# Moving the seven-product up-projection blocks of the FFN to even positions, one more of them, and emitting the input sums sooner

A Trainium2 kernel in Tile, reviewed for correctness before it was run.

## The reference

~~~python
import math
import jax, jax.numpy as jnp
from jax import lax
import numpy as np
D_MODEL = 1024
BATCH = 1
SEQ = 512
DEPTH = 2
HEAD_DIM = 64
BLOCK_Q = 128
NORM_EPS = 1e-6
MLA_HEADS = 8
MLA_Q_RANK = 256
MLA_KV_RANK = 128
MLA_NOPE = 64
MLA_ROPE = 32
MLA_V = 64
ROPE_BASE = 10000.0
DIFF_HEADS = 4
DIFF_QK = 64
DIFF_V = 2 * DIFF_QK
DIL_CONFIGS = ((128, 1), (512, 4), (2048, 16))
DIL_GROUPS = len(DIL_CONFIGS)
DIL_HEADS_PER_GROUP = 4
SB_HEADS = 4
D_FF = 2816
CONV_WIDTH = 3
EVEN_SPLITS = (MLA_Q_RANK, MLA_KV_RANK, MLA_ROPE,
               DIFF_HEADS * 2 * DIFF_QK, DIFF_HEADS * 2 * DIFF_QK, DIFF_HEADS * DIFF_V)
EVEN_IN = sum(EVEN_SPLITS)
EVEN_OUT = MLA_HEADS * MLA_V + DIFF_HEADS * DIFF_V
DIL_QKV = DIL_GROUPS * DIL_HEADS_PER_GROUP * HEAD_DIM
SB_QKV = SB_HEADS * HEAD_DIM
ODD_SPLITS = (DIL_QKV, DIL_QKV, DIL_QKV, SB_QKV, SB_QKV, SB_QKV)
ODD_IN = sum(ODD_SPLITS)
ODD_OUT = DIL_HEADS_PER_GROUP * HEAD_DIM + SB_QKV
N_EVEN = (DEPTH + 1) // 2
N_ODD = DEPTH // 2
kernel_name = "hybrid_mla_diff_dilated_stickbreak_convffn"
def rms_norm(x, g):
    xf = x.astype(jnp.float32)
    y = xf * lax.rsqrt(jnp.mean(xf * xf, axis=-1, keepdims=True) + NORM_EPS)
    return (y * g.astype(jnp.float32)).astype(x.dtype)
def alibi_slopes(n):
    return jnp.asarray(2.0 ** (-8.0 * np.arange(1, n + 1) / n), dtype=jnp.float32)
def split_cols(p, sizes):
    return jnp.split(p, np.cumsum(sizes)[:-1].tolist(), axis=-1)
def rope(x, pos):
    half = x.shape[-1] // 2
    inv = ROPE_BASE ** (-jnp.arange(half, dtype=jnp.float32) / half)
    ang = pos.astype(jnp.float32)[:, None] * inv
    cos, sin = jnp.cos(ang), jnp.sin(ang)
    xf = x.astype(jnp.float32)
    x1, x2 = xf[..., :half], xf[..., half:]
    return jnp.concatenate([x1 * cos - x2 * sin, x2 * cos + x1 * sin], axis=-1).astype(x.dtype)
def to_blocks(t):
    b, h, s, d = t.shape
    return t.reshape(b, h, s // BLOCK_Q, BLOCK_Q, d).transpose(2, 0, 1, 3, 4)
def from_blocks(t):
    nb, b, h, bq, d = t.shape
    return t.transpose(1, 2, 0, 3, 4).reshape(b, h, nb * bq, d)
def heads_first(t, n_heads):
    b, s, _ = t.shape
    return t.reshape(b, s, n_heads, -1).transpose(0, 2, 1, 3)
def heads_last(t):
    b, h, s, d = t.shape
    return t.transpose(0, 2, 1, 3).reshape(b, s, h * d)
def mla_attention(q_nope, q_rope, k_nope, k_rope, v):
    s_len = v.shape[2]
    scale = (MLA_NOPE + MLA_ROPE) ** -0.5
    kpos = jnp.arange(s_len)
    def block(args):
        i, qn, qr = args
        qpos = i * BLOCK_Q + jnp.arange(BLOCK_Q)
        s = (jnp.einsum('bhqd,bhkd->bhqk', qn, k_nope)
             + jnp.einsum('bhqr,bkr->bhqk', qr, k_rope)).astype(jnp.float32) * scale
        s = jnp.where(kpos[None, :] <= qpos[:, None], s, -jnp.inf)
        p = jax.nn.softmax(s, axis=-1)
        return jnp.einsum('bhqk,bhkd->bhqd', p.astype(v.dtype), v)
    out = lax.map(block, (jnp.arange(s_len // BLOCK_Q), to_blocks(q_nope), to_blocks(q_rope)))
    return from_blocks(out)
def diff_attention(q1, q2, k1, k2, v, lam, slopes):
    s_len = v.shape[2]
    scale = DIFF_QK ** -0.5
    kpos = jnp.arange(s_len)
    def block(args):
        i, a1, a2 = args
        qpos = i * BLOCK_Q + jnp.arange(BLOCK_Q)
        dist = (qpos[:, None] - kpos[None, :]).astype(jnp.float32)
        causal = dist >= 0
        bias = -slopes[:, None, None] * dist
        def probs(qb, kf):
            s = jnp.einsum('bhqd,bhkd->bhqk', qb, kf).astype(jnp.float32) * scale + bias
            return jax.nn.softmax(jnp.where(causal, s, -jnp.inf), axis=-1)
        p = probs(a1, k1) - lam * probs(a2, k2)
        return jnp.einsum('bhqk,bhkd->bhqd', p.astype(v.dtype), v)
    out = lax.map(block, (jnp.arange(s_len // BLOCK_Q), to_blocks(q1), to_blocks(q2)))
    return from_blocks(out)
def dilated_attention(q, k, v, slopes):
    b, g_n, hg, s_len, d = q.shape
    nb = s_len // BLOCK_Q
    scale = d ** -0.5
    qb = q.reshape(b, g_n, hg, nb, BLOCK_Q, d).transpose(3, 0, 1, 2, 4, 5)
    padded = []
    for g, (w, dil) in enumerate(DIL_CONFIGS):
        pad = ((0, 0), (0, 0), (w, 0), (0, 0))
        padded.append((jnp.pad(k[:, g], pad), jnp.pad(v[:, g], pad)))
    def block(args):
        i, qblk = args
        qpos = i * BLOCK_Q + jnp.arange(BLOCK_Q)
        outs, lses = [], []
        for g, (w, dil) in enumerate(DIL_CONFIGS):
            steps = np.arange(w // dil + 1) * dil
            local = np.arange(BLOCK_Q)[:, None] + w - steps[None, :]
            kp, vp = padded[g]
            kb = lax.dynamic_slice_in_dim(kp, i * BLOCK_Q, BLOCK_Q + w, axis=2)
            vb = lax.dynamic_slice_in_dim(vp, i * BLOCK_Q, BLOCK_Q + w, axis=2)
            kg = kb[:, :, local]
            vg = vb[:, :, local]
            steps_f = jnp.asarray(steps, dtype=jnp.float32)
            s = (jnp.einsum('bhqd,bhqnd->bhqn', qblk[:, g], kg).astype(jnp.float32) * scale
                 - slopes[g][:, None, None] * steps_f[None, None, :])
            valid = (qpos[:, None] - jnp.asarray(steps)[None, :]) >= 0
            s = jnp.where(valid, s, -jnp.inf)
            m = jnp.max(s, axis=-1, keepdims=True)
            e = jnp.exp(s - m)
            den = jnp.sum(e, axis=-1, keepdims=True)
            o = jnp.einsum('bhqn,bhqnd->bhqd', (e / den).astype(v.dtype), vg)
            outs.append(o.astype(jnp.float32))
            lses.append((m + jnp.log(den))[..., 0])
        wts = jax.nn.softmax(jnp.stack(lses, axis=0), axis=0)
        o = jnp.einsum('gbhq,gbhqd->bhqd', wts, jnp.stack(outs, axis=0))
        return o.astype(v.dtype)
    out = lax.map(block, (jnp.arange(nb), qb))
    return from_blocks(out)
def stick_breaking_attention(q, k, v):
    s_len = v.shape[2]
    scale = q.shape[-1] ** -0.5
    kpos = jnp.arange(s_len)
    def block(args):
        i, qblk = args
        qpos = i * BLOCK_Q + jnp.arange(BLOCK_Q)
        strict = kpos[None, :] < qpos[:, None]
        z = jnp.einsum('bhqd,bhkd->bhqk', qblk, k).astype(jnp.float32) * scale
        log_beta = jax.nn.log_sigmoid(z)
        log_keep = jnp.where(strict, jax.nn.log_sigmoid(-z), 0.0)
        after = lax.cumsum(log_keep, axis=3, reverse=True) - log_keep
        a = jnp.where(strict, jnp.exp(log_beta + after), 0.0)
        return jnp.einsum('bhqk,bhkd->bhqd', a.astype(v.dtype), v)
    out = lax.map(block, (jnp.arange(s_len // BLOCK_Q), to_blocks(q)))
    return from_blocks(out)
def causal_dwconv(h, w, b):
    c = h.shape[-1]
    y = lax.conv_general_dilated(h, w[:, None, :].astype(h.dtype), (1,), [(CONV_WIDTH - 1, 0)],
                                 dimension_numbers=('NWC', 'WIO', 'NWC'), feature_group_count=c)
    return y + b
def conv_ffn(h, w_up, conv_w, conv_b, w_down):
    u = causal_dwconv(h @ w_up, conv_w, conv_b)
    gate, up = jnp.split(u, 2, axis=-1)
    return (jax.nn.silu(gate) * up) @ w_down
def even_mixer(h, w_in, cq_g, w_uq, ckv_g, w_ukv, lam_q1, lam_k1, lam_q2, lam_k2,
               subln_g, w_out, layer_idx):
    b, s_len, _ = h.shape
    c_q, c_kv, k_rope, dq, dk, dv = split_cols(h @ w_in, EVEN_SPLITS)
    pos = jnp.arange(s_len)
    q = heads_first(rms_norm(c_q, cq_g) @ w_uq, MLA_HEADS)
    q_nope, q_rope = q[..., :MLA_NOPE], rope(q[..., MLA_NOPE:], pos)
    kv = heads_first(rms_norm(c_kv, ckv_g) @ w_ukv, MLA_HEADS)
    k_nope, v_mla = kv[..., :MLA_NOPE], kv[..., MLA_NOPE:]
    o_mla = mla_attention(q_nope, q_rope, k_nope, rope(k_rope, pos), v_mla)
    dq = dq.reshape(b, s_len, DIFF_HEADS, 2, DIFF_QK).transpose(0, 2, 3, 1, 4)
    dk = dk.reshape(b, s_len, DIFF_HEADS, 2, DIFF_QK).transpose(0, 2, 3, 1, 4)
    dv = heads_first(dv, DIFF_HEADS)
    lam_init = 0.8 - 0.6 * math.exp(-0.3 * layer_idx)
    f32 = jnp.float32
    lam = (jnp.exp(jnp.sum(lam_q1.astype(f32) * lam_k1.astype(f32)))
           - jnp.exp(jnp.sum(lam_q2.astype(f32) * lam_k2.astype(f32))) + lam_init)
    o_diff = diff_attention(dq[:, :, 0], dq[:, :, 1], dk[:, :, 0], dk[:, :, 1], dv, lam,
                            alibi_slopes(DIFF_HEADS))
    o_diff = rms_norm(o_diff, subln_g) * (1.0 - lam_init)
    return jnp.concatenate([heads_last(o_mla), heads_last(o_diff)], axis=-1) @ w_out
def odd_mixer(h, w_in, w_out):
    b, s_len, _ = h.shape
    cq, ck, cv, sq, sk, sv = split_cols(h @ w_in, ODD_SPLITS)
    def groups(t):
        return t.reshape(b, s_len, DIL_GROUPS, DIL_HEADS_PER_GROUP, HEAD_DIM).transpose(0, 2, 3, 1, 4)
    slopes = alibi_slopes(DIL_GROUPS * DIL_HEADS_PER_GROUP).reshape(DIL_GROUPS, DIL_HEADS_PER_GROUP)
    o_dil = dilated_attention(groups(cq), groups(ck), groups(cv), slopes)
    o_sb = stick_breaking_attention(heads_first(sq, SB_HEADS), heads_first(sk, SB_HEADS),
                                    heads_first(sv, SB_HEADS))
    return jnp.concatenate([heads_last(o_dil), heads_last(o_sb)], axis=-1) @ w_out
def setup_inputs(seed: int = 0) -> dict:
    key = jax.random.key(seed)
    ks = iter(jax.random.split(key, 32))
    def nrm(shape, scale):
        return jax.random.normal(next(ks), shape, jnp.float32) * scale
    def gain(shape):
        return 1.0 + nrm(shape, 0.05)
    D = D_MODEL
    return {
        "x": nrm((BATCH, SEQ, D), 1.0),
        "ev_pre_g": gain((N_EVEN, D)),
        "ev_w_in": nrm((N_EVEN, D, EVEN_IN), D ** -0.5),
        "ev_cq_g": gain((N_EVEN, MLA_Q_RANK)),
        "ev_w_uq": nrm((N_EVEN, MLA_Q_RANK, MLA_HEADS * (MLA_NOPE + MLA_ROPE)), MLA_Q_RANK ** -0.5),
        "ev_ckv_g": gain((N_EVEN, MLA_KV_RANK)),
        "ev_w_ukv": nrm((N_EVEN, MLA_KV_RANK, MLA_HEADS * (MLA_NOPE + MLA_V)), MLA_KV_RANK ** -0.5),
        "ev_lam_q1": nrm((N_EVEN, DIFF_QK), 0.1),
        "ev_lam_k1": nrm((N_EVEN, DIFF_QK), 0.1),
        "ev_lam_q2": nrm((N_EVEN, DIFF_QK), 0.1),
        "ev_lam_k2": nrm((N_EVEN, DIFF_QK), 0.1),
        "ev_subln_g": gain((N_EVEN, DIFF_V)),
        "ev_w_out": nrm((N_EVEN, EVEN_OUT, D), EVEN_OUT ** -0.5),
        "ev_post_g": gain((N_EVEN, D)),
        "od_pre_g": gain((N_ODD, D)),
        "od_w_in": nrm((N_ODD, D, ODD_IN), D ** -0.5),
        "od_w_out": nrm((N_ODD, ODD_OUT, D), ODD_OUT ** -0.5),
        "od_post_g": gain((N_ODD, D)),
        "ffn_pre_g": gain((DEPTH, D)),
        "ffn_w_up": nrm((DEPTH, D, 2 * D_FF), D ** -0.5),
        "ffn_conv_w": nrm((DEPTH, CONV_WIDTH, 2 * D_FF), CONV_WIDTH ** -0.5),
        "ffn_conv_b": nrm((DEPTH, 2 * D_FF), 0.01),
        "ffn_w_down": nrm((DEPTH, D_FF, D), D_FF ** -0.5),
        "ffn_post_g": gain((DEPTH, D)),
    }
def reference(x, ev_pre_g, ev_w_in, ev_cq_g, ev_w_uq, ev_ckv_g, ev_w_ukv, ev_lam_q1, ev_lam_k1,
              ev_lam_q2, ev_lam_k2, ev_subln_g, ev_w_out, ev_post_g, od_pre_g, od_w_in, od_w_out,
              od_post_g, ffn_pre_g, ffn_w_up, ffn_conv_w, ffn_conv_b, ffn_w_down, ffn_post_g):
    for i in range(DEPTH):
        j = i // 2
        if i % 2 == 0:
            h = rms_norm(x, ev_pre_g[j])
            h = even_mixer(h, ev_w_in[j], ev_cq_g[j], ev_w_uq[j], ev_ckv_g[j], ev_w_ukv[j],
                           ev_lam_q1[j], ev_lam_k1[j], ev_lam_q2[j], ev_lam_k2[j],
                           ev_subln_g[j], ev_w_out[j], i)
            x = x + rms_norm(h, ev_post_g[j])
        else:
            h = rms_norm(x, od_pre_g[j])
            h = odd_mixer(h, od_w_in[j], od_w_out[j])
            x = x + rms_norm(h, od_post_g[j])
        h = conv_ffn(rms_norm(x, ffn_pre_g[i]), ffn_w_up[i], ffn_conv_w[i], ffn_conv_b[i], ffn_w_down[i])
        x = x + rms_norm(h, ffn_post_g[i])
    return x
_drawn_inputs = setup_inputs
def setup_inputs(seed=0):
    import zlib
    import numpy as np
    out = dict(_drawn_inputs(seed))
    spreads = {}
    factors = {'ev_cq_g': 7.048,
     'ev_ckv_g': 3.572,
     'ev_lam_q2': 15.49,
     'ev_lam_k2': 56.303,
     'ffn_conv_b': 4.863,
     'ev_lam_q1': 8.0,
     'ev_lam_k1': 8.0,
     'ev_subln_g': 4.455}
    for name, (base, spread) in spreads.items():
        noise = np.random.default_rng([zlib.crc32(name.encode()), seed]).standard_normal(out[name].shape)
        drawn = base * np.exp(spread * noise) if base else spread * noise
        out[name] = __import__('jax').numpy.asarray(drawn.astype(out[name].dtype))
    for name, factor in factors.items():
        out[name] = (out[name] * factor).astype(out[name].dtype)
    return out
~~~

## The kernel before

This version passed the check below.

Parts that the change does not touch are left out, as marked.

~~~python
import math
from contextlib import ExitStack
import numpy as np
import concourse.bass as bass
import concourse.tile as tile
from concourse import mybir
F32 = mybir.dt.float32
F32R = mybir.dt.float32r
BF16 = mybir.dt.bfloat16
AF = mybir.ActivationFunctionType
ALU = mybir.AluOpType
PSUM = bass.MemoryType.PSUM
SYNC = mybir.DependencyInfo(mybir.DependencyClass.Sync, mybir.DependencyReason.DATA)
P = 128
S = 512
D = 1024
NT = S // P
KD = D // P
EPS = 1e-6
BIG = 1e30
FF = 2816
NF = FF // P
HF = NF // 2
LAM_INIT = 0.8 - 0.6 * math.exp(0.0)
WARM = 14
TURN = 4
ORDER = (3, 2, 1, 0)
LATER = (0, 1, 2, 3, 4, 5, 6, 7, 10, 8, 9)
PAIRED = [f for k in range(HF) for f in (k, HF + k)]
TAIL = 4
SEVEN = (5, 7, 9, 11, 13)
class Weights:
    def __init__(self, nc, pool, units, depth, raw_pool=None):
        self.nc, self.pool, self.units, self.depth = nc, pool, units, depth
        self.raw_pool = raw_pool or pool
        self.raws, self.made, self.pos = [], [], 0
    def load(self):
        src, w = self.units[len(self.raws)]
        raw = self.raw_pool.tile([P, 1024], F32, tag="wraw", name="wraw", bufs=3)
        self.nc.sync.dma_start(raw[:, :w], src)
        self.raws.append(raw)
    def _emit(self):
        n = len(self.made)
        if callable(self.units[n]):
            self.raws.append(None)
            self.made.append(self.units[n]())
            return
        if len(self.raws) == n:
            self.load()
        w = self.units[n][1]
        raw, self.raws[n] = self.raws[n], None
        h, l = self.pair()
        self.split(h, l, raw, w)
        self.made.append((h, l))
    def pair(self):
        return (self.pool.tile([P, 1024], F32R, tag="wh", name="wh"),
                self.pool.tile([P, 1024], F32R, tag="wl", name="wl"))
    def split(self, h, l, raw, w):
        self.nc.scalar.copy(h[:, :w], raw[:, :w])
        self.nc.vector.tensor_tensor(l[:, :w], raw[:, :w], h[:, :w].bitcast(F32), ALU.subtract)
    def ahead(self, n):
        while len(self.made) < min(len(self.units), n):
            self._emit()
    def next(self):
        self.ahead(self.pos + self.depth)
        r = self.made[self.pos]
        self.made[self.pos] = None
        self.pos += 1
        return r
def trunk(tc, A, out):
    nc = tc.nc
    PE, ACT, DVE, POOL = nc.tensor, nc.scalar, nc.vector, nc.gpsimd
    with ExitStack() as top:
        cst = top.enter_context(tc.tile_pool(name="cst", bufs=1))
        glob = top.enter_context(tc.tile_pool(name="glob", bufs=1))
        wpool = top.enter_context(tc.tile_pool(name="wpool", bufs=5))
        chp = top.enter_context(tc.tile_pool(name="chp", bufs=2))
        gap = top.enter_context(tc.tile_pool(name="gap", bufs=1))
        GAP = 32
        def spacer(pool, w):
            POOL.memset(pool.tile([P, w], F32, tag="spacer", name="spacer", bufs=1)[:, 0:1], 0.0)
        pp = top.enter_context(tc.tile_pool(name="pp", bufs=1, space=PSUM))
        BANKS = {"a": 3, "s": 2, "t": 1, "o": 1, "n": 1}
        def bank(tag, name, *shape):
            t = pp.tile([P, S], F32, tag=tag, name=name, bufs=BANKS[tag])
            if not shape:
                return t[:]
            n = math.prod(shape)
            names = "abc"[:len(shape)]
            return t[:, :n].rearrange(f"p ({' '.join(names)}) -> p {' '.join(names)}",
                                      **dict(zip(names, shape)))
        dpool = top.enter_context(tc.tile_pool(name="dram", bufs=1, space=bass.MemoryType.DRAM))
        tc_dram = [dpool.tile([S, D], F32, tag=f"spill{n}", name=f"spill{n}") for n in range(2)]
        X = [glob.tile([P, D], F32, tag=f"X{i}", name=f"X{i}") for i in range(NT)]
        lead = cst.tile([P, 80], F32, tag="lead", name="lead")
        POOL.memset(lead[:, 0:1], 0.0)
        ident = cst.tile([P, P], F32, tag="ident", name="ident")
        epst = cst.tile([P, 4], F32, tag="epst", name="epst")
        mhalf = cst.tile([P, 4], F32, tag="mhalf", name="mhalf")
        spacer(gap, GAP)
        def load_x(i):
            nc.sync.dma_start(X[i][:], A["x"][i * P:(i + 1) * P, :])
        load_x(3)
        def up_sums(src):
            raws = []
            lo, hi = slice(0, S), slice(S, 2 * S)
            def unit(n):
                if n == 0:
                    for z in range(2):
                        raws.append(wpool.tile([P, 1024], F32, tag="wraw", name="wraw", bufs=3))
                        nc.sync.dma_start(raws[z][:], src[z])
                a, b = raws
                h, l = W.pair()
                if n == 0:
                    W.split(h, l, a, 1024)
                elif n == 1:
                    DVE.tensor_tensor(a[:, lo], a[:, lo], b[:, lo], ALU.subtract)
                    DVE.tensor_tensor(b[:, lo], b[:, lo], b[:, hi], ALU.add)
                    W.split(h, l, b, 1024)
                elif n == 2:
                    DVE.tensor_tensor(b[:, hi], b[:, hi], a[:, lo], ALU.subtract)
                    W.split(h, l, b[:, hi], S)
                else:
# ... lines 124 to 127 left out
        def ffn_units(layer):
            up = []
            for f in range(NF):
                if f in SEVEN:
                    up += up_sums(A["ffn_w_up"][layer, f])
                else:
# ... lines 134 to 153 left out
        W = Weights(nc, wpool, units, 5)
        def gain(name, row):
            g = glob.tile([P, D], F32, tag="gain", name="gain", bufs=2)
# ... lines 157 to 161 left out
        def rstd(ms, more=None):
            n = ms.shape[1]
            v = chp.tile([P, 4], F32, tag="rv", name="rv", bufs=4)
            r = chp.tile([P, 4], F32, tag="rr", name="rr", bufs=4)
# ... lines 166 to 170 left out
        def mean_square(src):
            w = src.shape[1]
            junk = chp.tile([P, D], BF16, tag="junk", name="junk", bufs=1)
            ms = chp.tile([P, 1], F32, tag="ms", name="ms", bufs=4)
            ACT.activation(junk[:, :w], src, AF.Square, scale=w ** -0.5, accum_out=ms[:])
            return rstd(ms[:])
        def new_xnT():
            return (glob.tile([P, KD, S], F32R, tag="xh", name="xh"),
                    glob.tile([P, KD, S], F32R, tag="xl", name="xl"))
        def normalise(i, g, xnT, tags, xn=None):
            r = mean_square(X[i][:])
            if xn is None:
                xn = chp.tile([P, D], F32, tag="s", name="xn")
# ... lines 184 to 195 left out
        def part_of(t, ms, n, a, g, between=None, dve_first=False):
# ... lines 197 to 205 left out
            junk = chp.tile([P, D], BF16, tag="junk", name="junk", bufs=1)
# ... lines 207 to 211 left out
        def begin(pool=None, tag="s"):
            return ((pool or chp).tile([P, D], F32, tag=tag, name="t", **({"bufs": 2} if tag in ("z", "sp") else {})),
                    begin_sum())
        def begin_sum():
            return chp.tile([P, 2], F32, tag="ms", name="ms2", bufs=4)
# ... lines 217 to 253 left out
        def down_weights(layer, sp, g_tile, t2):
# ... lines 255 to 261 left out
            def raw(pool, tag, k, c=slice(0, 2 * S)):
                r = pool.tile([P, 1024], F32, tag=tag, name="wraw", bufs=3)
                nc.sync.dma_start(r[:, :c.stop - c.start], src[k, :, c])
                return r
            def unit(n):
                if n < 2 * HF:
# ... lines 268 to 277 left out
                    else:
                        b = held.pop(k)
                        if k == 3:
                            t = glob.tile([P, KD, S], F32, tag="xh", name="t2")
# ... lines 282 to 300 left out
        def ffn(layer, xnT, pending, final):
            with ExitStack() as es:
                fp = es.enter_context(tc.tile_pool(name=f"fp{layer}", bufs=1, reuse_waits="tile"))
                sp = es.enter_context(tc.tile_pool(name=f"fs{layer}", bufs=3, reuse_waits="tile"))
                cw = fp.tile([P, NF, 2, 4], F32, tag="cw", name="cw")
                nc.sync.dma_start(cw[:], A["ffn_conv"][layer])
                g_tile = lambda: (fp.tile([P, 1024], F32R, tag="gh", name="gh", bufs=HF),
                                  fp.tile([P, 1024], F32R, tag="gl", name="gl", bufs=HF))
                spacer(fp, 80)
                spill = tc_dram[layer]
                t2 = {}
                down[layer] = down_weights(layer, sp, g_tile, t2)
                xh, xl = xnT
                w4 = [W.next() for _ in range(4)]
                u4 = [bank(tag, "u") for tag in "ssot"]
                for half in (1, 0):
                    t = slice(half * 2 * P, (half + 1) * 2 * P)
                    for k in range(KD):
                        if half and pending and k in ((2, 6) if len(pending) > 1 else (6,)):
                            pending.pop(0)()
                        wh, wl = w4[k // 2]
                        for c in range(4):
                            b = (k % 2) * S + c * P
                            mm3(u4[c][:, t], wh[:, b:b + P], wl[:, b:b + P], xh[:, k, t], xl[:, k, t],
                                k == 0, k == KD - 1)
                early, hold, homes = [], {}, {}
                def home(key):
                    if key not in homes:
                        pool, tag = {"X": (glob, key), "g": (glob, "gain"), "s": (chp, "s"), "x": (glob, "xl")}[key[0]]
                        if key == "xl":
                            homes[key] = pool.tile([P, KD, S], F32, tag=tag, name="hold")[:].rearrange("p a b -> p (a b)")
                            t2.update({j: homes[key][:, 1024 + j * S:1024 + (j + 1) * S] for j in range(3)})
                        else:
                            homes[key] = pool.tile([P, 1024], F32, tag=tag, name="hold", bufs=2 if key[0] in "gs" else 1)
                    return homes[key]
                whole = {3: "X3", 4: "X2", 5: "X1", 6: "X0", 10: "xl", 0: "g0", 1: "g1", 8: "s0", 9: "s1"}
                parts = {7: ("X3", "X2", "X1"), 2: ("g0", "g1", "s0")}
                def blocks(k):
                    if k in whole:
                        v = home(whole[k])[:].rearrange("p (a b) -> p a b", b=P)
                        return v[:, 1:4:2], v[:, 0:4:2], v[:, 4:6]
                    return [home(n)[:, 768:].rearrange("p (a b) -> p a b", b=P) for n in parts[k]]
                sums = [g_tile() for _ in range(4)]
                def x_block(k0, t0):
                    return [x[:, k0:k0 + 4, t0:t0 + 256] for x in (xh, xl)]
                def x_sums():
                    raw = [chp.tile([P, D], F32, tag="s", name="xsum") for _ in range(2)]
                    raw += [glob.tile([P, D], F32, tag=f"X{i}", name="xsum") for i in (3, 2)]
                    a, b, c, d = [r[:] for r in raw]
                    def whole_block(o, k0, t0):
                        h, l = x_block(k0, t0)
                        o = o.rearrange("p (a b) -> p a b", b=256)
                        DVE.tensor_tensor(o, h.bitcast(F32), l.bitcast(F32), ALU.add)
                    def sub(o, x, y):
                        DVE.tensor_tensor(o, x, y, ALU.subtract)
                    def parts(n, x):
                        h, l = sums[n]
                        return [lambda: ACT.copy(h[:], x), lambda: sub(l[:], x, h[:].bitcast(F32))]
                    return ([lambda: whole_block(a, 0, 0), lambda: whole_block(b, 0, 256), lambda: sub(a, b, a)]
                            + parts(0, a)
                            + [lambda: whole_block(c, 4, 256), lambda: sub(b, c, b)] + parts(2, b)
                            + [lambda: sub(c, c, a)] + parts(1, c)
                            + [lambda: whole_block(d, 4, 0), lambda: sub(d, d, c)] + parts(3, d))
                steps = None
                def seven(u, p5):
                    z1, z2 = u[0][:, :256], u[0][:, 256:]
                    c21, c22 = u[1][:, :256], u[1][:, 256:]
                    def product(o, w, half, x, fresh):
                        for k in range(4):
                            b = slice(half * S + k * P, half * S + (k + 1) * P)
                            xs = [v[:, k] if isinstance(x, list) else v[:, k * 256:(k + 1) * 256] for v in x]
                            mm3(o, w[0][:, b], w[1][:, b], *xs, fresh and k == 0, k == 3, not fresh)
                    wa = W.next()
                    product(c21, wa, 0, x_block(0, 0), True)
                    ACT.copy(z1, c21)
                    wb = W.next()
                    p = bank("t", "p5")[:, :256]
                    product(p, wb, 0, sums[0], True)
                    ACT.copy(p5, p)
                    wc = W.next()
                    product(c21, wc, 0, sums[1], False)
                    DVE.tensor_tensor(z2, c21, p5, ALU.add)
                    product(z1, wa, 1, x_block(4, 0), False)
                    wd = W.next()
                    product(c21, wd, 0, sums[2], False)
                    DVE.tensor_tensor(c22, c21, p5, ALU.add)
                    product(z2, wd, 1, x_block(4, 256), False)
                    product(c21, wb, 1, sums[3], False)
                y1 = None
                for n, f in enumerate(PAIRED):
                    if 3 <= n < min(SEVEN):
                        steps = x_sums() if n == 3 else steps
                        for _ in range(8 if n < min(SEVEN) - 1 else len(steps)):
                            if steps:
                                steps.pop(0)()
                    both = [bank(t, "u") for t in "as"] if n in SEVEN else None
                    y = sp.tile([P, 2, S], F32, tag="y", name="y")
                    if n == 2:
                        for i in ORDER:
                            nc.sync.dma_start(spill[i * P:(i + 1) * P, :], X[i][:])
                    if both:
                        seven(both, y[:, 1, :256])
                    for z in range(2):
                        if n < 2:
                            u = u4[2 * n + z]
                        elif both:
                            u = both[z]
                        else:
                            u = bank("as"[z], "u")
                            wh, wl = W.next()
                            for k in range(KD):
                                b = slice(k * P, (k + 1) * P)
                                mm3(u, wh[:, b], wl[:, b], xh[:, k], xl[:, k], k == 0, k == KD - 1)
                        c = cw[:, f, z]
                        ACT.activation(y[:, z], u, AF.Identity, bias=c[:, 3:4], scale=c[:, 2:3])
                        DVE.scalar_tensor_tensor(y[:, z, 1:], u[:, :S - 1], c[:, 1:2], y[:, z, 1:],
                                                 ALU.mult, ALU.add)
                        DVE.scalar_tensor_tensor(y[:, z, 2:], u[:, :S - 2], c[:, 0:1], y[:, z, 2:],
                                                 ALU.mult, ALU.add)
                    ACT.activation(y[:, 0], y[:, 0], AF.Silu)
                    v = [y[:, z].rearrange("p (a b) -> p a b", b=P) for z in range(2)]
                    if n % 2 == 0:
                        DVE.tensor_tensor(y[:, 0], y[:, 0], y[:, 1], ALU.mult)
                        y1, p1, q1 = y, v[0][:, 1::2], v[0][:, 0::2]
                        s1, s2 = v[1][:, 0:2], v[1][:, 2:4]
                        continue
                    k = n // 2
                    p2, q2, s4 = hold[k] = blocks(k)
                    if k in whole:
                        DVE.tensor_tensor(home(whole[k])[:, :S], y[:, 0], y[:, 1], ALU.mult)
                    else:
                        DVE.tensor_tensor(p2, v[0][:, 1::2], v[1][:, 1::2], ALU.mult)
                        DVE.tensor_tensor(q2, v[0][:, 0::2], v[1][:, 0::2], ALU.mult)
                    DVE.tensor_tensor(s1, q1, q2, ALU.add)
                    DVE.tensor_tensor(s2, s1, p1, ALU.subtract)
                    DVE.tensor_tensor(q1, p1, q1, ALU.subtract)
                    DVE.tensor_tensor(s4, s2, p2, ALU.subtract)
                    g = g_tile()
                    split(g[0][:], g[1][:], y1[:].rearrange("p a b -> p (a b)"))
                    early.append(g)
                tags = {"d": "tn", "a": "as", "b": "as", "c": "ao"}
                bk = {(m, s): bank(tags[m][s], "acc") for s in range(2) for m in "dabc"}
                def product(m, s, g, at, w, half, first, last, more=False, part=slice(0, S)):
                    t = slice(at * P, (at + 1) * P)
                    c = slice(half * S + part.start, half * S + part.stop)
                    mm3(bk[m, s][:, part], g[0][:, t], g[1][:, t], w[0][:, c], w[1][:, c], first, last, more)
                later = []
                def split_later():
                    k = LATER[len(later)]
                    g = g_tile()
                    if k in whole:
                        split(g[0][:, :768], g[1][:, :768], home(whole[k])[:, :768])
                    else:
                        vs = [x[:].rearrange("p (a b) -> p a b", b=P) for x in g]
                        for at, src in zip((slice(1, 4, 2), slice(0, 4, 2), slice(4, 6)), hold[k]):
                            split(vs[0][:, at], vs[1][:, at], src)
                    later.append(g)
                for k in range(HF):
                    w1, w2 = W.next(), W.next()
                    for s in range(2):
                        g = early[k]
                        for m, at, w, half in (("d", 7 - s, w2, 0), ("a", 3 - 2 * s, w1, 0),
                                               ("b", 2 - 2 * s, w2, 1), ("c", 5 - s, w1, 1)):
                            product(m, s, g, at, w, half, k == 0, k == HF - 1)
                    if k < 3:
                        ACT.copy(t2[k], w2[0][:, :S].bitcast(F32))
                        DVE.tensor_tensor(t2[k], t2[k], w2[1][:, :S].bitcast(F32), ALU.add)
                    if k >= HF - 3:
                        split_later()
                uu = sp.tile([P, 2, S], F32, tag="y", name="uu")
                for s in range(2):
                    ACT.copy(uu[:, s], bk["d", s])
                    for m in "abc":
                        DVE.tensor_tensor(uu[:, s], uu[:, s], bk[m, s], ALU.add)
                PLAN = {"a": (lambda s: 3 - 2 * s, 0, 0), "b": (lambda s: 5 - s, 0, 1), "c": (lambda s: 2 - 2 * s, 1, 0)}
                def later_product(m, s, n, ws, part=slice(0, S), fresh=False):
                    at, w, half = PLAN[m]
                    product(m, s, later[n], at(s), ws[w], half, fresh and n == HF - TAIL, n == HF - 1, not fresh, part)
                early_q = []
                for n in range(HF - TAIL):
                    ws = [W.next(), W.next()]
                    if len(later) < HF:
                        split_later()
                    for s in range(2):
                        for m in "abc":
# ... lines 486 to 494 left out
                    if n == 5:
                        for i in ORDER:
                            X[i] = glob.tile([P, D], F32, tag=f"X{i}", name=f"X{i}")
# ... lines 498 to 509 left out
                if final:
                    tmp = glob.tile([P, D], F32, tag="gain", name="tmp", bufs=2)
                    sub, mul, add = ALU.subtract, ALU.mult, ALU.add
                    def square(ms, n, src):
                        w = src.shape[1]
                        junk = chp.tile([P, D], BF16, tag="junk", name="junk", bufs=1)
# ... lines 516 to 520 left out
                    with tc.manual_schedule(engines={DVE.engine, ACT.engine, POOL.engine}):
# ... lines 522 to 547 left out
                        v = chp.tile([P, 4], F32, tag="rv", name="rv", bufs=4)
# ... lines 549 to 559 left out
                        r = chp.tile([P, 4], F32, tag="rr", name="rr", bufs=4)
# ... lines 561 to 606 left out
        def even():
            with ExitStack() as es:
                ap = es.enter_context(tc.tile_pool(name="ea", bufs=1, reuse_waits="tile"))
                dqk = [ap.tile([P, 2, S], F32, tag=f"dqk{h}", name=f"dqk{h}") for h in range(4)]
                dq, dk = [t[:, 0] for t in dqk], [t[:, 1] for t in dqk]
                dv = ap.tile([P, NT, 512], F32, tag="dv", name="dv")
                oM = (ap.tile([P, 4, S], F32R, tag="omh", name="omh"),
                      ap.tile([P, 4, S], F32R, tag="oml", name="oml"))
# ... lines 615 to 618 left out
                g_pre = glob.tile([P, D], F32, tag="gain", name="gain", bufs=2)
# ... lines 620 to 632 left out
                def softmax_negated(sc, ps, table, n, bufs, reads=None, st=None):
                    s = sc.tile([P, S], F32, tag="s", name="s", bufs=bufs)
                    if st is None:
                        st = sc.tile([P, 2], F32, tag="st", name="st", bufs=6)
                    m = DVE.tensor_tensor_reduce(out=s[:, :n], in0=ps, in1=table, scale=1.0, scalar=3e38,
                                                 op0=ALU.add, op1=ALU.min, accum_out=st[:, 0:1])
                    if reads is not None:
                        reads.append(m.ins.name)
# ... lines 641 to 643 left out
                def transposed(sc, s, nb, on_act, tag, bufs=3):
# ... lines 645 to 647 left out
                    pt = sc.tile([P, 4, P], F32, tag="pt", name="pt", bufs=bufs)
# ... lines 649 to 653 left out
                with ExitStack() as e1:
                    mp = e1.enter_context(tc.tile_pool(name="em", bufs=1, reuse_waits="tile"))
                    mq = [mp.tile([P, S], F32, tag=f"mq{h}", name=f"mq{h}") for h in range(8)]
                    mk = [mp.tile([P, S], F32, tag=f"mk{h}", name=f"mk{h}") for h in range(8)]
                    mv = mp.tile([P, NT, 512], F32, tag="mv", name="mv")
# ... lines 659 to 664 left out
                    def scaled(i, r):
                        xn = chp.tile([P, D], F32, tag="s", name="xn")
# ... lines 667 to 759 left out
                    with ExitStack() as e2:
                        cp = e2.enter_context(tc.tile_pool(name="ec", bufs=1, reuse_waits="tile"))
                        cgain = cp.tile([P, 384], F32, tag="cgain", name="cgain")
                        rtab = cp.tile([P, NT, 2, 32], F32, tag="rtab", name="rtab")
                        qtab = cp.tile([P, 2, S], F32, tag="qtab", name="qtab")
                        cT = (cp.tile([P, 3, S], F32R, tag="cth", name="cth"),
                              cp.tile([P, 3, S], F32R, tag="ctl", name="ctl"))
# ... lines 767 to 771 left out
                        for i in ORDER:
# ... lines 773 to 782 left out
                            ctok = cp.tile([P, 4, P], F32, tag="ctok", name="ctok", bufs=2)
                            cf = ctok[:].rearrange("p a b -> p (a b)")
                            ra = cp.tile([P, 2, 32], F32, tag="ra", name="ra", bufs=2)
# ... lines 786 to 828 left out
                    sc = e1.enter_context(tc.tile_pool(name="esc", bufs=1, reuse_waits="tile"))
                    mmask = sc.tile([P, S], F32, tag="mmask", name="mmask")
                    nc.scalar.dma_start(mmask[:], A["mla_mask"])
                    def score(p2, i, z):
                        def f(_):
# ... lines 834 to 837 left out
                            rd = sc.tile([P, 1], F32, tag="rd", name="rd", bufs=4)
# ... lines 839 to 844 left out
                    def turn(p2, i, z):
                        def f(s):
                            if i == 0:
                                pts[p2, z] = sc.tile([P, 1280], F32, tag="pt", name="pt", bufs=3)
# ... lines 849 to 852 left out
                            for j in range(0, i + 1, 2):
                                n = min(2, i + 1 - j)
                                c = off[j] + (i - j) * P
                                d = off[j + 1] - off[j] - P
# ... lines 857 to 893 left out
                sc = es.enter_context(tc.tile_pool(name="esd", bufs=1, reuse_waits="tile"))
                oD = (sc.tile([P, 4, S], F32R, tag="odh", name="odh"),
                      sc.tile([P, 4, S], F32R, tag="odl", name="odl"))
                subg = sc.tile([P, P], F32, tag="subg", name="subg")
                nc.scalar.dma_start(subg[:], A["ev_subln_g"][0:1, :].partition_broadcast(P))
                lamb = sc.tile([P, 4, 64], F32, tag="lamb", name="lamb")
                nc.scalar.dma_start(lamb[:], A["ev_lam"].partition_broadcast(P))
                reads = []
                neglam = sc.tile([P, 1], F32, tag="neglam", name="neglam")
                alibi = sc.tile([P, 4, S], F32, tag="alibi", name="alibi")
                nc.scalar.dma_start(alibi[:], A["alibi"])
                lj = sc.tile([P, 64], F32, tag="lj", name="lj")
                ls = sc.tile([P, 2], F32, tag="ls", name="ls")
# ... lines 907 to 909 left out
                le = sc.tile([P, 2], F32, tag="le", name="le")
                ACT.activation(le[:], ls[:], AF.Exp)
                ld = sc.tile([P, 1], F32, tag="ld", name="ld")
# ... lines 913 to 915 left out
                epsp = sc.tile([P, 1], F32, tag="epsp", name="epsp")
                POOL.memset(epsp[:], P * EPS)
                g_post, g_next = gain("ev_post_g", 0), gain("ffn_pre_g", 0)
                wx = es.enter_context(tc.tile_pool(name="ewx", bufs=2, reuse_waits="tile"))
# ... lines 920 to 922 left out
                def pair():
                    if len(W2.made) < 2:
                        return make()
                    return [ap.tile([P, D], F32R, tag=f"dqk{n}", name="wo") for n in range(2)]
# ... lines 927 to 930 left out
                def score(h, i):
                    if i == ORDER[0]:
                        otoks[h] = sc.tile([P, NT, P], F32, tag="otok", name="otok2", bufs=2)
# ... lines 934 to 938 left out
                    st = sc.tile([P, 8], F32, tag="st", name="st", bufs=11)
                    e = [sc.tile([P, S], F32, tag="s", name="s", bufs=5)[:, :w] for _ in range(2)]
                    for z in range(2):
                        DVE.tensor_tensor_reduce(out=e[z], in0=ps[z], in1=alibi[:, h, 384 - i * P:], scale=1.0,
                                                 scalar=3e38, op0=ALU.add, op1=ALU.min, accum_out=st[:, 1 - z:2 - z])
                    return e, st
                def exps(a):
# ... lines 946 to 957 left out
                def value(h, i):
                    def f(a):
# ... lines 960 to 964 left out
                        jk = sc.tile([P, P], BF16, tag="jk", name="jk")
                        ACT.activation(jk[:], otok[:, i], AF.Square, accum_out=st[:, 7:8])
                        r = chp.tile([P, 1], F32, tag="rr", name="rr", bufs=4)
# ... lines 968 to 986 left out
                BANK = {3: "aa", 2: "an", 1: "ss", 0: "aa"}
# ... lines 988 to 1035 left out
                with tc.manual_schedule(engines={PE.engine, DVE.engine, ACT.engine, POOL.engine}):
                    for n in range(len(units) + 4):
# ... lines 1038 to 1041 left out
                        elif len(wout) < 4:
                            W.ahead(min(len(W.made) + 1, W.pos - len(busy) + 5))
                        elif n == 15:
                            W.ahead(W.pos + 4)
# ... lines 1046 to 1063 left out
                with tc.manual_schedule(engines={PE.engine, DVE.engine, ACT.engine, POOL.engine}):
                    for n, i in enumerate(ORDER):
                        t, ms = begin() if n < 2 else (ap.tile([P, D], F32, tag=f"dqk{n}", name="t"), begin_sum())
# ... lines 1067 to 1089 left out
        def odd(xnT, pending, order):
            xh, xl = xnT
            with ExitStack() as es:
                ap = es.enter_context(tc.tile_pool(name="oa", bufs=1, reuse_waits="tile"))
                cq = [ap.tile([P, S], F32, tag=f"cq{u}", name=f"cq{u}") for u in range(6)]
                ck = [ap.tile([P, S], F32, tag=f"ck{u}", name=f"ck{u}") for u in range(6)]
                cv = ap.tile([P, NT, 256], F32, tag="cv", name="cv")
                cv12 = ap.tile([P, 4, 512], F32, tag="cv12", name="cv12")
                tab12 = ap.tile([P, 2, 4, P], F32, tag="tab12", name="tab12")
                oS = (ap.tile([P, 2, S], F32R, tag="osh", name="osh"),
                      ap.tile([P, 2, S], F32R, tag="osl", name="osl"))
                st0, on = [ap.tile([P, NT, 4, 2], F32, tag=tag, name=tag) for tag in ("st0", "on")]
                st12, by_r = [ap.tile([P, 4, 4, 2], F32, tag=tag, name=tag) for tag in ("st12", "by_r")]
                shares = [ap.tile([P, 4, 8], F32, tag=f"share{n}", name="share")[:, :, :4] for n in range(2)]
                spare = [ap.tile([P, 4, 256], F32, tag=f"spare{n}", name="spare") for n in range(2)]
                sb = es.enter_context(tc.tile_pool(name="sb", bufs=1, reuse_waits="tile"))
                sq, sk = [[t[:, u] for u in range(2)] for t in (sb.tile([P, 2, S], F32, tag="sq", name="sq"),
                                                                sb.tile([P, 2, S], F32, tag="sk", name="sk"))]
                sv = sb.tile([P, NT, 256], F32, tag="sv", name="sv")
                smask = sb.tile([P, S], F32, tag="smask", name="smask")
                tri = sb.tile([P, 2, P], F32R, tag="tri", name="tri")
                trif = sb.tile([P, 2, P], F32, tag="z", name="trif", bufs=2)
# ... lines 1112 to 1142 left out
                for i in ORDER:
# ... lines 1144 to 1155 left out
                    st = chp.tile([P, 512], F32, tag="s", name="vst")
# ... lines 1157 to 1172 left out
                def sb_scores(u):
                    zs = [sb.tile([P, 1280], F32, tag="z", name="z", bufs=2) for _ in range(2)]
# ... lines 1175 to 1186 left out
                    for z in zs:
                        sp = sb.tile([P, 1280], F32, tag="sp", name="sp", bufs=2)
                        DVE.tensor_scalar(sp[:], z[:], 40.0, None, ALU.min)
                        ACT.activation(sp[:], sp[:], AF.Exp)
                        sps.append(sp)
# ... lines 1192 to 1195 left out
                def sb_weights(z, sp):
                    sh = sb.tile([P, 1280], F32R, tag="sh", name="sh")
                    sl = sb.tile([P, 1280], F32R, tag="sl", name="sl")
# ... lines 1199 to 1240 left out
                def score12(hp, rp):
                    zp = [bank("s", "z12", 2, 2, P) for _ in range(2)]
                    s = s12[hp, rp] = sb.tile([P, 2, 2, 2, P], F32, tag=("sp", "z")[hp], name="s12", bufs=2)
                    nm = sb.tile([P, 2, 2], F32, tag="nm12", name="nm12", bufs=2)
# ... lines 1245 to 1252 left out
                    for y in range(2):
                        h = 2 * hp + y
                        for rr in range(2):
                            r = 2 * rp + rr
                            top_, sum_ = st12[:, r, h, 0:1], st12[:, r, h, 1:2]
                            for g in range(2):
                                DVE.tensor_tensor_reduce(
                                    out=s[:, y, rr, g], in0=zp[y][:, rr, g], in1=tab12[:, g, h], scale=1.0,
                                    scalar=(3e38 if g == 0 else nm[:, y, rr:rr + 1]), op0=ALU.add, op1=ALU.min,
                                    accum_out=(nm[:, y, rr:rr + 1] if g == 0 else top_))
                            ACT.activation(s[:, y, rr], s[:, y, rr], AF.Exp, bias=top_, scale=-1.0, accum_out=sum_)
                tab0 = sb.tile([P, 4, 256], F32, tag="sh", name="tab0")
                nc.sync.dma_start(tab0[:], A["dil_tab0"])
                span0 = {i: (max(0, i - 1), (i + 1 - max(0, i - 1)) * P) for i in range(NT)}
                def score0(i, banks):
                    j0, w = span0[i]
                    z = [bank(t, "z0", 2, 256) for t in banks]
                    s = s0[i] = [ap.tile([P, 2, 256], F32, tag=f"{'cq' if i > 1 else 'ck'}{2 + 2 * (i % 2) + u}", name="s0")
# ... lines 1271 to 1276 left out
                    for u in range(2):
                        for hh in range(2):
# ... lines 1279 to 1281 left out
                            DVE.tensor_tensor_reduce(out=o, in0=z[hh][:, u, :w], in1=tab0[:, h, 256 - w:], scale=1.0,
                                                     scalar=3e38, op0=ALU.add, op1=ALU.min, accum_out=top_)
                            ACT.activation(o, o, AF.Exp, bias=top_, scale=-1.0, accum_out=sum_)
                def share(own, other, n, c):
                    own, other = own[:, c], other[:, c]
                    m, e = [sb.tile([P, k, 4, 4], F32, tag=f"sm{n}{k}", name="sm")[:, :, c] for k in (1, 2)]
                    DVE.tensor_tensor(m[:, 0], own[:, :, :, 0], other[:, :, :, 0], ALU.min)
                    for k, st in enumerate((own, other)):
                        DVE.tensor_tensor(e[:, k], m[:, 0], st[:, :, :, 0], ALU.subtract)
# ... lines 1291 to 1296 left out
                def exchange(n, src, dst):
                    d = dpool.tile([S, 8], F32, tag=f"stat{n}", name="stat")
# ... lines 1299 to 1307 left out
                def turned_to(n):
                    tag, pool = (("spare0", ap), ("spare1", ap), ("sl", sb))[n % 3]
                    return pool.tile([P, 4, 256], F32, tag=tag, name="pt")[:]
# ... lines 1311 to 1365 left out
                W2.pair = lambda: [pool.tile([P, D], F32R, tag=tag, name="wo") for pool, tag in homes.pop(0)]
                wo2 = []
                with tc.manual_schedule(engines={PE.engine, DVE.engine, ACT.engine, POOL.engine}):
# ... lines 1369 to 1389 left out
                    oG = [[ap.tile([P, S], F32R, tag=f"{t}{k}", name="og") for k in range(2)] for t in ("cq", "ck")]
# ... lines 1391 to 1522 left out
def kernel(**inputs):
# ... lines 1524 to 1527 left out
    A = {n: nc.dram_tensor(f"in_{n}", v.shape, mybir.dt.from_np(v.dtype), kind="ExternalInput").ap()
         for n, v in arrays.items()}
    out = nc.dram_tensor("out_0_dram", (S, D), F32, kind="ExternalOutput").ap()
# ... lines 1531 to 1535 left out
~~~

## The change

The FFN up-projection computes some of its 22 channel blocks with a Winograd-style scheme: seven half-size products in place of eight, using precomputed input sums and weight sums. The change moves these blocks from positions 5, 7, 9, 11, 13 to 4, 6, 8, 10, 12, 14, so that six blocks save a product instead of five. The sixteen steps that build the input sums must now be finished by position 4, so the per-trip step count is raised.

~~~diff
--- before.py
+++ after.py
@@ -27,9 +27,9 @@
 ORDER = (3, 2, 1, 0)
 LATER = (0, 1, 2, 3, 4, 5, 6, 7, 10, 8, 9)
 PAIRED = [f for k in range(HF) for f in (k, HF + k)]
 TAIL = 4
-SEVEN = (5, 7, 9, 11, 13)
+SEVEN = (4, 6, 8, 10, 12, 14)
 class Weights:
     def __init__(self, nc, pool, units, depth, raw_pool=None):
         self.nc, self.pool, self.units, self.depth = nc, pool, units, depth
         self.raw_pool = raw_pool or pool
@@ -389,9 +389,9 @@
                 y1 = None
                 for n, f in enumerate(PAIRED):
                     if 3 <= n < min(SEVEN):
                         steps = x_sums() if n == 3 else steps
-                        for _ in range(8 if n < min(SEVEN) - 1 else len(steps)):
+                        for _ in range(16 if n < min(SEVEN) - 1 else len(steps)):
                             if steps:
                                 steps.pop(0)()
                     both = [bank(t, "u") for t in "as"] if n in SEVEN else None
                     y = sp.tile([P, 2, S], F32, tag="y", name="y")
~~~

## The check

The check is the build for the chip, then a run in the instruction-level simulator with its race detector on. The run must end, and the outputs must be finite and agree with the reference within bounds. The ways it can end:

A. it passes
B. a data race: two accesses to the same memory (SBUF, PSUM or DRAM) that nothing orders, a PSUM bank conflict among them
C. a semaphore race: a wait that different increments can meet, or an increment or clear that is not ordered with a wait and can change what the wait sees
D. deadlock or hang: instructions wait on each other for ever, whether the build finds the cycle, the simulator stops, or the run times out
E. NaN or inf turns up in an output or on the way
F. wrong values: finite, but they differ from the reference by more than the check allows
G. a read of memory that was never written or still holds another tile's data, or an access out of bounds
H. the build refuses the kernel: no space, an operand or instruction that the hardware rules do not allow, or a check of the builder such as low-precision accumulation
I. the chip stops the program with an error

## The review, before the run

**Weight stream.** `ffn_units` and the `ffn` loop both test `SEVEN`. A listed block takes four `W.next()` calls (`wa`, `wb`, `wc`, `wd`) and any other takes two. Up units grow from 17·2+5·4=54 to 16·2+6·4=56 on both sides. The first eight units are still ordinary, and `w4` takes four of them. `up_sums` reads `src[0]` and `src[1]` as 512-column halves, which matches the ordinary eight-block layout. No repacking appears necessary.

**Raw and split slots.** `wraw` has three slots and a seven-product block holds two until its fourth unit. Seven-product and ordinary blocks alternated before and still do. From position 15 on the stream is identical counted from its end. Safe.

**Input sums.** `x_sums` has 3+2+2+2+1+2+2+2=16 steps. With `min(SEVEN)`=4 only n=3 enters the branch. There `n < min(SEVEN) - 1` is false, so `len(steps)` empties the list and the new 16 is never used. Tags X3 and X2 are rewritten after the n=2 spill DMAs, which Tile orders. Home `s0` comes at n=5, after the sums. Safe.

**gh/gl slots.** There are 11 slots. After n=13 there are seven early tiles plus four sums, exactly 11. The eighth early tile comes at n=15, after the sums' last use at n=14. Safe.

**y tile.** `y[:, 1, :256]` serves as scratch `p5`. On an even n, y must survive as `y1` into the next trip. Three slots cover this, and `p5` is dead before the `AF.Identity` write. Safe.

**PSUM slot counts.** `both` takes one "a" and one "s", and `p` takes "t", which `u4[3]` released after n=1. No cyclic wait.

**PSUM written bits.** In `seven`, the bank `u[0]` never receives a starting matmul.
- `ACT.copy(z1, c21)` seeds columns 0–255, and `product(z1, wa, 1, x_block(4, 0), False)` accumulates on them.
- `DVE.tensor_tensor(z2, c21, p5, ALU.add)` seeds columns 256–511, and `product(z2, wd, 1, ..., False)` accumulates on them.

The Trainium skill's PSUM page says ScalarE and VectorE writes do not set the bits, and a non-starting matmul overwrites where the bit is clear. Both seeds survive only if the bank's previous matmul user left all 512 columns set.

"a" has three slots. Before the change, n=2, 3 and 4 were ordinary and each filled an "a" bank with a starting 512-column group. With rotation, n=5 therefore took a bank with every bit set.

Now only n=2 and n=3 precede the first seven-product block. In rotation n=4 takes the third bank, last used before n=2. While `u4` holds "ssot", the `pending` callbacks can use only "a" and "n". If they are the normalisations with transposes, they pack 128-column transposes into a bank. Each starting transpose clears the whole 2 KiB bank's bits and sets only its own columns. The last one would leave 128 of 512 columns set.

The first matmul on z1 would then overwrite its seed, and half of z2 would lose its seed too. The gate of `PAIRED[4]`=2 would be wrong in 128 of 2816 channels, in both layers. The values stay finite, and the error is far above rounding. From n=6 on, in rotation, each seven-product block takes an "a" bank that has had a full starting group, so those blocks are safe.

**What remains open.** The tags of the pending transposes, the bodies of `normalise` and `mm3`, and the slot choice are not visible. If n=4 reuses the bank of n=2, or the earlier user filled all 512 columns, the result is right.

**c21 and c22.** c21 starts fresh, and c22 is only written by DVE and never accumulated by PE. Safe.

**Numerics.** One more Winograd block in split float32r adds rounding only.

**Least trust:** the unstarted accumulation into `u[0]` at n=4.

A 29%, B 2%, C 1%, D 4%, E 1%, F 59%, G 2%, H 2%, I 0%.

Forecast: F.

## The result

The version gave wrong values.

~~~text
output 0 (1, 512, 1024): relative error 1.446e-01 (under 2e-2 is asked for); farthest at (0, 317, 381): 3.3758463859558105 for 0.3714614510536194
~~~

## The repair

A later version passed the same check. Against the failing version:

~~~diff
--- before.py
+++ after.py
@@ -22,19 +22,19 @@
 NF = FF // P
 HF = NF // 2
 LAM_INIT = 0.8 - 0.6 * math.exp(0.0)
 WARM = 14
 TURN = 4
 ORDER = (3, 2, 1, 0)
 LATER = (0, 1, 2, 3, 4, 5, 6, 7, 10, 8, 9)
 PAIRED = [f for k in range(HF) for f in (k, HF + k)]
 TAIL = 4
-SEVEN = (4, 6, 8, 10, 12, 14)
+SEVEN = (6, 8, 10, 11, 13, 14)
 class Weights:
     def __init__(self, nc, pool, units, depth, raw_pool=None):
         self.nc, self.pool, self.units, self.depth = nc, pool, units, depth
         self.raw_pool = raw_pool or pool
         self.raws, self.made, self.pos = [], [], 0
     def load(self):
         src, w = self.units[len(self.raws)]
         raw = self.raw_pool.tile([P, 1024], F32, tag="wraw", name="wraw", bufs=3)
         self.nc.sync.dma_start(raw[:, :w], src)
@@ -384,19 +384,19 @@
                     wd = W.next()
                     product(c21, wd, 0, sums[2], False)
                     DVE.tensor_tensor(c22, c21, p5, ALU.add)
                     product(z2, wd, 1, x_block(4, 256), False)
                     product(c21, wb, 1, sums[3], False)
                 y1 = None
                 for n, f in enumerate(PAIRED):
                     if 3 <= n < min(SEVEN):
                         steps = x_sums() if n == 3 else steps
-                        for _ in range(16 if n < min(SEVEN) - 1 else len(steps)):
+                        for _ in range(5 if n < min(SEVEN) - 1 else len(steps)):
                             if steps:
                                 steps.pop(0)()
                     both = [bank(t, "u") for t in "as"] if n in SEVEN else None
                     y = sp.tile([P, 2, S], F32, tag="y", name="y")
                     if n == 2:
                         for i in ORDER:
                             nc.sync.dma_start(spill[i * P:(i + 1) * P, :], X[i][:])
                     if both:
                         seven(both, y[:, 1, :256])
~~~

## Which parts matter

Each of these was run through the same check:

- only the part of the repair at lines 31 to 31 (from `SEVEN = (4, 6, 8, 10, 12, 14)`) of the failing version: passed the check
- only the part of the repair at lines 393 to 393 (from `for _ in range(16 if n < min(SEVEN) - 1 else len(steps)):`) of the failing version: gave wrong values, as before

## Why

The fault follows from `SEVEN = (4, 6, 8, 10, 12, 14)`, most probably from its first entry. `seven` never starts an accumulation group in `u[0]`, the "a" bank that holds the gate half. It seeds that bank from other engines with `ACT.copy(z1, c21)` and `DVE.tensor_tensor(z2, c21, p5, ALU.add)`. It then accumulates with `product(z1, wa, 1, x_block(4, 0), False)` and `product(z2, wd, 1, x_block(4, 256), False)`.

The Trainium skill's PSUM page says that ScalarE and VectorE writes do not touch the written bits. A matmul without the start flag adds where the bit is set and overwrites where it is clear. The seeds therefore live only in the columns whose bits were already set.

"a" has three banks. Trips n=0 and n=1 use `u4`, which takes tags "ssot", so the first ordinary block to fill an "a" bank is n=2.
- Before the change, n=2, 3 and 4 filled "a" banks with full 512-column groups. If slots rotate, these are all three banks, and n=5 found a full one.
- In the failing version only n=2 and n=3 come first. If slots rotate, n=4 gets the third bank, in the state left by a user before the ordinary FFN blocks.

Where bits are clear, z1 keeps only its last product and loses the copied c21. z2 loses c21 + p5. The gate of channel block `PAIRED[4]` = 2, which is 128 of 2816 channels, comes out finite and wrong in each layer affected. The square root of 128/2816 is about 0.21, so a relative error of 1.446e-01 is the right order of magnitude. This is an estimate, not a derivation.

The runs exclude most other readings.
- The repaired list also has six entries, so the number of blocks is not the fault.
- It contains 6, 8, 10 and 14, so an even position as such is not the fault. That clears the use of `y[:, 1, :256]` as scratch in a tile that must survive as `y1`.
- With only the `SEVEN` line repaired, `min(SEVEN)` is 6 and the step count is still 16. All sixteen steps of `x_sums` are then emitted at n=3, as in the failing version, and that passed. Early emission of the sums is not the fault.
- Positions 4 and 12 are the only entries missing from the passing list. If slots rotate, position 12 has the same bank history as 8 and 10, with a full group behind it in its "a" bank. Position 4 is the one that differs.

The `SEVEN` line alone removes the fault: the first seeded block moves to n=6, behind four ordinary blocks that use "a" banks. The step-count line has nothing to do with it. With `min(SEVEN)` = 4 only n=3 enters the branch, `n < min(SEVEN) - 1` is false, and `len(steps)` is used whatever the other number is. That part alone rebuilds the failing program and duly fails. In the full repair it only spreads the steps 5, 5 and 6 over three trips.

For this order the repair gives right values, which is more than silencing a check. It leaves the construct as it was: the seeds still depend on the bank's earlier users.

The evidence does not settle which slot n=4 received, which instruction last wrote that bank, or how many columns were clear. The packed starting transposes that the review suggested are plausible, but their tags are in lines left out. Changing only the 4 was not run.

## On a chip

If the written bits are the cause, it would also do harm on a trn2 chip: the PSUM page reports as measured that ScalarE and VectorE writes leave the bits alone and that a matmul without the start flag overwrites where the bit is clear. There would be wrong numbers and no error, and which columns are wrong would depend on the bank's earlier users.

## The review in hindsight

The review was right in letter and, as far as the runs show, in place. The deciding step was to ask which matmul had started the group in `u[0]`, to find none, and then to count the users of the three "a" banks. "Now only n=2 and n=3 precede the first seven-product block" counts the users of "a" alone, and it states the difference that most probably separates the passing orders from the failing one.

It also saw that the new 16 is never used, which the run of that part alone agrees with. It cleared the even positions, the eleven gh/gl slots and the early sums correctly, as the passing list and the `SEVEN`-only run show.

The account of packed transposes leaving 128 of 512 columns set was a supposition. The review marked it with "If" and listed what it could not see. No run confirms that detail. The forecast needed only that some columns of the bank were clear.

## What to carry to other kernels

When VectorE or ScalarE seeds a PSUM bank on trn2 with values other than zero and matmuls without the start flag add to it, the result depends on the earlier matmul users of that physical bank. When such a block moves earlier, or the number of banks under its tag changes, count the full-width starting groups that precede it against the number of banks. The count is a check and no proof of safety: it does not show which slot the block gets, or whether a user in between clears the bits. The error is silent and can be finite. The construct can be avoided by putting the seed through the PE with a starting matmul, or by adding it after evacuation. Two groups open at once in the same bank and quadrant must not both start there, because the second start clears the bits of the first.
